# A change to a kernel

A Trainium2 kernel in Tile. Each change is traced through the code before it is run; then its result is given, and at the end why.

## The inputs

From the reference program:

~~~python
D_MODEL = 1024
BATCH = 1
SEQ = 2048
DEPTH = 1
D_INNER = 2 * D_MODEL
M_WIDTH = D_INNER // 2
M_HEADS = 4
M_DV = M_WIDTH // M_HEADS
M_DQK = M_DV // 2
M_QK = M_HEADS * M_DQK
M_CHUNK = 128
GATE_CAP = 15.0
S_WIDTH = D_INNER - M_WIDTH
S_HEADDIM = 64
S_HEADS = S_WIDTH // S_HEADDIM
S_GROUPS = 2
S_STATE = 128
S_CONV = 4
S_CHUNK = 128
S_CONV_CH = S_WIDTH + 2 * S_GROUPS * S_STATE
EPS = 1e-6
IN_SIZES = (M_QK, M_QK, M_WIDTH, M_HEADS, M_HEADS, M_WIDTH, M_WIDTH, S_WIDTH, S_CONV_CH, S_HEADS)
D_IN_PROJ = sum(IN_SIZES)
SPLIT_POINTS = tuple(int(p) for p in np.cumsum(IN_SIZES)[:-1])
kernel_name = "hymba_mlstm_ssd_parallel_heads"
_first_inputs = setup_inputs
~~~

The reference program's inputs, by name, type and shape:

~~~text
x: float32 [1, 2048, 1024]
norm_w: float32 [1, 1024]
w_in: float32 [1, 1024, 6680]
b_igate: float32 [1, 4]
b_fgate: float32 [1, 4]
conv_w: float32 [1, 1536, 4]
conv_b: float32 [1, 1536]
dt_bias: float32 [1, 16]
a_log: float32 [1, 16]
d_skip: float32 [1, 16]
mlstm_norm_w: float32 [1, 1024]
ssd_norm_w: float32 [1, 1024]
w_out: float32 [1, 2048, 1024]
final_norm_w: float32 [1024]
~~~

## The kernel

This version passes the check below.

~~~python
from contextlib import ExitStack
import concourse.bass as bass
import concourse.tile as tile
from concourse import mybir
from concourse._compat import with_exitstack
from concourse.masks import make_identity
F32 = mybir.dt.float32
F32R = mybir.dt.float32r
AF = mybir.ActivationFunctionType
ALU = mybir.AluOpType
PSUM = bass.MemoryType.PSUM
DRAM = bass.MemoryType.DRAM
P = 128
DM = 1024
KT = DM // P
SEQ = 2048
SEG = 512
NSEG = SEQ // SEG
NCH = SEG // P
NBLK = SEQ // P
MH = 4
DV = 256
SH = 16
SG = 2
HPG = SH // SG
HD = 64
GW = HPG * HD
CAP = 15.0
EPS = 1e-6
OFF_Q, OFF_K, OFF_V, OFF_I, OFF_O, OFF_ZM, OFF_ZS, OFF_X, OFF_DT = (
    0, 512, 1024, 2048, 2056, 3080, 4104, 5128, 6664)
OFF_B = OFF_X + 1024
OFF_C = OFF_B + 256
NG = 24
NEARLY = 4
NEG = -1.0e30
ONE = (DV * EPS) ** 0.5
LOG1P = [2.0 / (2 * i + 1) for i in range(8)]
PHASES = ["h0", "h1", "g0", "h2", "h3", "g1"]
def bc(ap, n):
    return ap.unsqueeze(len(ap.shape)).broadcast_to(list(ap.shape) + [n])
@with_exitstack
def hybrid_layer(ctx, tc, x, norm_w, w_in, b_igate, b_fgate, conv_w, conv_b, dt_bias,
                 a_log, d_skip, mlstm_norm_w, ssd_norm_w, w_out, final_norm_w, out):
    nc = tc.nc
    ctx.enter_context(tc.manual_schedule(engines={mybir.EngineType.PE}))
    x, out = x[0], out[0]
    w_in, w_out = w_in[0], w_out[0]
    dram = ctx.enter_context(tc.tile_pool(name="dram", bufs=1, space=DRAM))
    cst = ctx.enter_context(tc.tile_pool(name="cst", bufs=1))
    psp = ctx.enter_context(tc.tile_pool(name="psp", bufs=3, space=PSUM))
    psr = ctx.enter_context(tc.tile_pool(name="psr", bufs=5, space=PSUM))
    def pj_tile():
        return psp.tile([P, 512], F32, tag="pj", name="pj")
    def rc_tile():
        return psr.tile([P, 512], F32, tag="rc", name="rc")
    ident = cst.tile([P, P], F32, name="ident")
    make_identity(nc, ident)
    ones = cst.tile([P, P], F32, name="ones")
    nc.vector.memset(ones, 1.0)
    tri = cst.tile([P, P], F32, name="tri")
    nc.gpsimd.affine_select(out=tri, in_=ones, pattern=[[1, P]], compare_op=ALU.is_ge,
                            fill=0.0, base=0, channel_multiplier=-1)
    maskneg = cst.tile([P, P], F32, name="maskneg")
    nc.vector.tensor_scalar(maskneg, tri, -NEG, NEG, op0=ALU.mult, op1=ALU.add)
    mhalf = cst.tile([P, 1], F32, name="mhalf")
    nc.vector.memset(mhalf, -0.5)
    nwc = cst.tile([P, KT], F32, name="nwc")
    nc.sync.dma_start(nwc, norm_w[0].rearrange("(k p) -> p k", p=P))
    gbias = cst.tile([P, NG], F32, name="gbias")
    nc.sync.dma_start(gbias[:, 0:4], b_igate[0].partition_broadcast(P))
    nc.sync.dma_start(gbias[:, 4:8], b_fgate[0].partition_broadcast(P))
    nc.sync.dma_start(gbias[:, 8:24], dt_bias[0].partition_broadcast(P))
    abc = cst.tile([P, SH], F32, name="abc")
    nc.sync.dma_start(abc, a_log[0].partition_broadcast(P))
    nc.scalar.activation(abc, abc, AF.Exp)
    nc.vector.tensor_scalar_mul(abc, abc, -1.0)
    dcol = cst.tile([P, SG, HPG // 2], F32, name="dcol")
    for i in range(2):
        nc.sync.dma_start(dcol[i * HD:(i + 1) * HD],
                          d_skip[0].rearrange("(g r i) -> i g r", g=SG, i=2)[i].partition_broadcast(HD))
    rg = cst.tile([P, NBLK, SG], F32, name="rg")
    cw = cst.tile([P, 12, 4], F32, name="cw")
    nc.sync.dma_start(cw, conv_w[0].rearrange("(t p) k -> p t k", p=P))
    cb = cst.tile([P, 12], F32, name="cb")
    nc.sync.dma_start(cb, conv_b[0].rearrange("(t p) -> p t", p=P))
    nwo = cst.tile([P, 16], F32, name="nwo")
    nc.sync.dma_start(nwo[:, 0:8], mlstm_norm_w[0].rearrange("(t p) -> p t", p=P))
    nc.sync.dma_start(nwo[:, 8:16], ssd_norm_w[0].rearrange("(t p) -> p t", p=P))
    nc.vector.tensor_scalar_mul(nwo[:, 0:8], nwo[:, 0:8], float(DV) ** 0.5)
    halo = cst.tile([P, 12, 3], F32, name="halo")
    nc.vector.memset(halo, 0.0)
    mcar = cst.tile([MH, 1], F32, name="mcar")
    nc.vector.memset(mcar, 0.0)
    mixd = [[dram.tile([P, 2, SEG], F32, name=f"mixh{s}_{h}") for h in range(MH)]
            + [dram.tile([P, 4, SEG], F32, name=f"mixg{s}_{g}") for g in range(SG)]
            for s in range(NSEG)]
    mrowd = [dram.tile([2, MH, SEG], F32, name=f"mrow{s}") for s in range(NSEG)]
    arowd = [dram.tile([NCH, SH, P], F32, name=f"arow{s}") for s in range(NSEG)]
    yd = [dram.tile([P, 512], F32, name=f"yd{b}") for b in range(NEARLY)]
    w8p = ctx.enter_context(tc.tile_pool(name="w8p", bufs=12))
    rawp = ctx.enter_context(tc.tile_pool(name="rawp", bufs=3))
    def w8_tile(nm):
        return w8p.tile([P, 4, 512], F32R, tag="w8", name=nm)
    def load_block(cols):
        n = sum(c[1] for c in cols)
        hi, lo = [], []
        for hf in range(2):
            th, tl = w8_tile("whi"), w8_tile("wlo")
            for q in range(2):
                k0 = hf * 4 + q * 2
                raw = rawp.tile([P, 2, 512], F32, tag="raw", name="raw")
                o = 0
                for (c0, w) in cols:
                    nc.sync.dma_start(
                        raw[:, :, o:o + w],
                        w_in[k0 * P:(k0 + 2) * P, c0:c0 + w].rearrange("(k p) c -> p k c", p=P))
                    o += w
                nc.scalar.copy(th[:, 2 * q:2 * q + 2, :n], raw[:, :, :n])
                nc.vector.tensor_sub(tl[:, 2 * q:2 * q + 2, :n], raw[:, :, :n],
                                     th[:, 2 * q:2 * q + 2, :n].bitcast(F32))
            hi += [th[:, i, :] for i in range(4)]
            lo += [tl[:, i, :] for i in range(4)]
        return hi, lo
    work = ExitStack()
    pp = work.enter_context(tc.tile_pool(name="pp", bufs=1))
    def pt(shape, tag, bufs, nm=None, dt=F32):
        return pp.tile(shape, dt, tag=tag, name=nm or tag, bufs=bufs)
    S = {}
    clock = [0]
    due = []
    def later(n, fn):
        due.append((clock[0] + n, fn))
    def tick(n=1):
        clock[0] += n
        for t, fn in list(due):
            if t <= clock[0]:
                due.remove((t, fn))
                fn()
    def norm_chunk(s, c):
        r0 = s * SEG + c * P
        xt = rawp.tile([P, DM], F32, tag="raw", name="xt")
        nc.sync.dma_start(xt, x[r0:r0 + P, :])
        ss = pt([P, 2], "ss", 3)
        for i in range(2):
            jk = pt([P, 512], "jk", 1, dt=mybir.dt.bfloat16)
            nc.scalar.activation(jk, xt[:, i * 512:(i + 1) * 512], AF.Square,
                                 accum_out=ss[:, i:i + 1])
        rs = pt([P, 1], "rs", 3)
        nc.gpsimd.tensor_tensor(rs, ss[:, 0:1], ss[:, 1:2], op=ALU.add)
        nc.gpsimd.tensor_scalar(rs, rs, 1.0 / DM, EPS, op0=ALU.mult, op1=ALU.add)
        nc.gpsimd.tensor_tensor(rs, rs, mhalf, op=ALU.pow)
        nc.vector.tensor_scalar_mul(xt, xt, rs)
        S["x", s, c] = xt
    def norm_ahead(s, n):
        for c in range(n):
            norm_chunk(s, c)
            yield
    def prep_seg(s):
        hi = [w8_tile("hhi") for _ in range(2)]
        lo = [w8_tile("hlo") for _ in range(2)]
        S[s, "hi"] = [hi[k // 4][:, k % 4, :] for k in range(KT)]
        S[s, "lo"] = [lo[k // 4][:, k % 4, :] for k in range(KT)]
        for c in range(NCH):
            if ("x", s, c) not in S:
                norm_chunk(s, c)
            xt = S.pop(("x", s, c))
            for hf in range(2):
                ps = pj_tile()
                for i in range(4):
                    k = hf * 4 + i
                    nc.tensor.transpose(ps[:, i * P:(i + 1) * P], xt[:, k * P:(k + 1) * P], ident)
                d = slice(c * P, (c + 1) * P)
                for i in range(4):
                    k = hf * 4 + i
                    nc.scalar.activation(hi[hf][:, i, d], ps[:, i * P:(i + 1) * P], AF.Copy,
                                         scale=nwc[:, k:k + 1])
                    nc.vector.scalar_tensor_tensor(lo[hf][:, i, d], ps[:, i * P:(i + 1) * P],
                                                   nwc[:, k:k + 1], hi[hf][:, i, d].bitcast(F32),
                                                   op0=ALU.mult, op1=ALU.subtract)
            yield
    def ch_group(s, ps, W, col):
        hh, hl = S[s, "hi"], S[s, "lo"]
        whi, wlo = W
        c = slice(col, col + P)
        for k in range(KT):
            nc.tensor.matmul(ps, lhsT=whi[k][:, c], rhs=hh[k], start=(k == 0), stop=False)
            nc.tensor.matmul(ps, lhsT=whi[k][:, c], rhs=hl[k], start=False, stop=False)
            nc.tensor.matmul(ps, lhsT=wlo[k][:, c], rhs=hh[k], start=False, stop=(k == KT - 1))
            if k == KT // 2 - 1:
                yield
    def tk_group(s, ps, c, W, col, n):
        hh, hl = S[s, "hi"], S[s, "lo"]
        whi, wlo = W
        t = slice(c * P, (c + 1) * P)
        w = slice(col, col + n)
        for k in range(KT):
            nc.tensor.matmul(ps, lhsT=hh[k][:, t], rhs=whi[k][:, w], start=(k == 0), stop=False)
            nc.tensor.matmul(ps, lhsT=hh[k][:, t], rhs=wlo[k][:, w], start=False, stop=False)
            nc.tensor.matmul(ps, lhsT=hl[k][:, t], rhs=whi[k][:, w], start=False, stop=(k == KT - 1))
            if k == KT // 2 - 1 and n == 512:
                yield
    def gates(s, graw):
        y = pt([P, NCH, 20], "y", 1)
        li = pt([P, NCH, MH], "li", 1)
        th = pt([P, NCH, 8], "th", 1)
        nc.scalar.activation(th, graw[:, :, 0:8], AF.Tanh, scale=1.0 / CAP)
        nc.vector.tensor_scalar_mul(li, th[:, :, 0:4], CAP)
        nc.vector.tensor_scalar_mul(y[:, :, 0:4], th[:, :, 4:8], -CAP)
        nc.vector.tensor_copy(y[:, :, 4:20], graw[:, :, 8:24])
        yf = y.rearrange("p c n -> p (c n)")
        e = pt([P, NCH * 20], "ge", 1)
        nc.vector.scalar_tensor_tensor(e, yf, -1.0, yf, op0=ALU.mult, op1=ALU.max)
        nc.scalar.activation(e, e, AF.Exp, scale=-1.0)
        z = pt([P, NCH * 20], "gz", 1)
        nc.vector.tensor_scalar_add(z, e, 2.0)
        nc.vector.reciprocal(z, z)
        nc.vector.tensor_mul(z, z, e)
        z2 = pt([P, NCH * 20], "gz2", 1)
        nc.vector.tensor_mul(z2, z, z)
        pl = pt([P, NCH * 20], "gpl", 1)
        nc.vector.tensor_scalar_mul(pl, z2, LOG1P[7])
        for i in range(6, 0, -1):
            nc.vector.scalar_tensor_tensor(pl, pl, LOG1P[i], z2, op0=ALU.add, op1=ALU.mult)
        nc.vector.scalar_tensor_tensor(pl, pl, LOG1P[0], z, op0=ALU.add, op1=ALU.mult)
        sp = pt([P, NCH, 20], "sp", 2)
        nc.vector.scalar_tensor_tensor(sp.rearrange("p c n -> p (c n)"), yf, 0.0, pl,
                                       op0=ALU.max, op1=ALU.add)
        cs = pt([P, NCH, 20], "cs", 1)
        nc.vector.tensor_scalar_mul(cs[:, :, 0:4], sp[:, :, 0:4], -1.0)
        nc.vector.tensor_mul(cs[:, :, 4:20], sp[:, :, 4:20],
                             abc.unsqueeze(1).broadcast_to([P, NCH, SH]))
        yield
        ps = rc_tile()
        n = NCH * 20
        csf = cs.rearrange("p c n -> p (c n)")
        nc.tensor.matmul(ps[:, 0:n], lhsT=tri, rhs=csf, start=True, stop=True)
        nc.tensor.matmul(ps[:, 128:128 + n], lhsT=ones, rhs=csf, start=True, stop=True)
        cum = pt([P, NCH, 20], "cum", 2)
        nc.vector.tensor_copy(cum.rearrange("p c n -> p (c n)"), ps[:, 0:n])
        tot = pt([P, NCH, 20], "tot", 1)
        nc.vector.tensor_copy(tot.rearrange("p c n -> p (c n)"), ps[:, 128:128 + n])
        yield
        ps = rc_tile()
        for c in range(NCH):
            nc.tensor.transpose(ps[0:SH, c * P:(c + 1) * P], cum[:, c, 4:20], ident)
        aT = pt([SH, SEG], "bc", 5)
        nc.vector.tensor_copy(aT, ps[0:SH, :])
        nc.sync.dma_start(arowd[s].rearrange("c h l -> h c l"), aT.rearrange("h (c l) -> h c l", l=P))
        rows = []
        for src in (lambda c: cs[:, c, 0:4], lambda c: li[:, c, :], lambda c: cum[:, c, 0:4]):
            ps = rc_tile()
            for c in range(NCH):
                nc.tensor.transpose(ps[0:MH, c * P:(c + 1) * P], src(c), ident)
            t = pt([MH, SEG], "bc", 5)
            nc.vector.tensor_copy(t, ps[0:MH, :])
            rows.append(t)
        yield
        lfT, liT, bT = rows
        mp = pt([MH, NCH], "mp", 1)
        nc.vector.tensor_copy(mp[:, 0:1], mcar)
        nc.vector.tensor_tensor_scan(lfT, lfT, liT, mcar, op0=ALU.add, op1=ALU.max)
        mT = lfT
        nc.vector.tensor_copy(mp[:, 1:NCH], mT.rearrange("h (c l) -> h c l", l=P)[:, 0:NCH - 1, P - 1])
        nc.vector.tensor_copy(mcar, mT[:, SEG - 1:SEG])
        nc.vector.tensor_sub(bT, bT, mT)
        nc.sync.dma_start(mrowd[s][0], bT)
        nc.vector.tensor_tensor(liT.rearrange("h (c l) -> h c l", l=P),
                                bT.rearrange("h (c l) -> h c l", l=P), bc(mp, P), op=ALU.add)
        nc.scalar.activation(liT, liT, AF.Exp)
        nc.sync.dma_start(mrowd[s][1], liT)
        yield
        ps = rc_tile()
        for c in range(NCH):
            nc.tensor.transpose(ps[:, c * MH:(c + 1) * MH], mT[:, c * P:(c + 1) * P], ident[0:MH, 0:MH])
        emj = pt([P, NCH, MH], "emj", 2)
        nc.scalar.activation(emj.rearrange("p c h -> p (c h)"), ps[:, 0:NCH * MH], AF.Exp, scale=-2.0)
        nc.vector.tensor_scalar_mul(emj, emj, DV * EPS)
        u = pt([P, NCH, MH], "u", 2)
        nc.vector.tensor_sub(u, li, cum[:, :, 0:4])
        dend = pt([P, NCH, SH], "dend", 2)
        nc.vector.tensor_sub(dend, tot[:, :, 4:20], cum[:, :, 4:20])
        nc.scalar.activation(dend, dend, AF.Exp)
        nc.vector.tensor_mul(dend, dend, sp[:, :, 4:20])
        cdec = pt([P, NCH, SH], "cdec", 2)
        nc.scalar.activation(cdec, tot[:, :, 4:20], AF.Exp)
        S[s, "g"] = dict(sp=sp, cum=cum, emj=emj, u=u, dend=dend, cdec=cdec)
        yield
    def proj_head(s, h):
        qT = pt([P, SEG], "pa", 4, "qT")
        kT = pt([P, SEG], "pa", 4, "kT")
        v = pt([P, NCH, DV + 1], "p4", 6, "v")
        gt = pt([P, NCH, DV], "p4", 6, "gt")
        nc.gpsimd.memset(v[:, :, DV:DV + 1], ONE)
        S[s, h] = (qT, kT, v, gt)
        q0, v0 = (OFF_Q + h * P, P), (OFF_V + h * DV, DV)
        k0 = (OFF_K + h * P, P)
        def values(W):
            for c in range(0, NCH, 2):
                ps = pj_tile()
                for i in range(2):
                    yield from tk_group(s, ps[:, i * DV:(i + 1) * DV], c + i, W, 2 * P, DV)
                    if i == 0:
                        yield
                nc.scalar.copy(v[:, c:c + 2, 0:DV], ps.rearrange("p (a b) -> p a b", b=DV))
                yield
        def values_gates(W):
            graw = pt([P, NCH, NG], "graw", 1)
            for c in range(NCH):
                ps = pj_tile()
                n = DV + NG
                yield from tk_group(s, ps[:, 0:n], c, W, 0, n)
                nc.scalar.copy(v[:, c, 0:DV], ps[:, 0:DV])
                nc.vector.tensor_add(graw[:, c, :], ps[:, DV:n], gbias)
                if c == NCH - 1:
                    gq.append(gates(s, graw))
                yield
        def opens(W):
            for c in range(NCH):
                ps = pj_tile()
                yield from tk_group(s, ps, c, W, 0, 512)
                sg = pt([P, 512], "sg", 2)
                nc.scalar.activation(sg, ps, AF.Sigmoid)
                nc.vector.tensor_mul(gt[:, c, :], ps[:, DV:], sg[:, DV:])
                nc.gpsimd.tensor_mul(gt[:, c, :], gt[:, c, :], sg[:, 0:DV])
                yield
        def keys(W):
            for i, t in enumerate((qT, kT)):
                ps = pj_tile()
                yield from ch_group(s, ps, W, i * P)
                if i == 0:
                    nc.scalar.activation(t, ps, AF.Copy, scale=float(P) ** -0.5)
                else:
                    nc.scalar.copy(t, ps)
                yield
        ozm = [(OFF_O + h * DV, DV), (OFF_ZM + h * DV, DV)]
        if h == 0:
            yield from values_gates(load_block([v0, (OFF_I, 8), (OFF_DT, SH)]))
            yield from opens(load_block(ozm))
            yield from keys(load_block([q0, k0]))
        else:
            yield from opens(load_block(ozm))
            W = load_block([q0, k0, v0])
            yield from values(W)
            yield from keys(W)
    def proj_group(s, g):
        xs = [pt([P, 2, SEG], "p4", 6, "xs") for _ in range(2)]
        zg = [pt([P, 2, SEG], "p4", 6, "zg") for _ in range(2)]
        bT = pt([P, SEG], "pa", 4, "bT")
        cT = pt([P, SEG], "pa", 4, "cT")
        S[s, "s", g] = (xs, zg, bT, cT)
        def conv(W, jobs):
            for (i, t, dst) in jobs:
                ps = pj_tile()
                yield from ch_group(s, ps, W, i * P)
                raw = pt([P, SEG + 3], "cv", 2)
                nc.gpsimd.tensor_copy(raw[:, 0:3], halo[:, t, :])
                nc.scalar.copy(raw[:, 3:SEG + 3], ps)
                nc.gpsimd.tensor_copy(halo[:, t, :], raw[:, SEG:SEG + 3])
                nc.vector.tensor_scalar(dst, raw[:, 0:SEG], cw[:, t, 0:1], cb[:, t:t + 1],
                                        op0=ALU.mult, op1=ALU.add)
                for j in range(1, 4):
                    nc.vector.scalar_tensor_tensor(dst, raw[:, j:j + SEG], cw[:, t, j:j + 1], dst,
                                                   op0=ALU.mult, op1=ALU.add)
                sg = pt([P, 512], "sg", 2)
                nc.scalar.activation(sg, dst, AF.Sigmoid)
                nc.gpsimd.tensor_mul(dst, dst, sg)
                yield
        yield from conv(load_block([(OFF_X + g * GW, GW)]),
                        [(i, g * 4 + i, xs[i // 2][:, i % 2, :]) for i in range(4)])
        yield from conv(load_block([(OFF_B + g * P, P), (OFF_C + g * P, P)]),
                        [(0, 8 + g, bT), (1, 10 + g, cT)])
        W = load_block([(OFF_ZS + g * GW, GW)])
        for i in range(4):
            ps = pj_tile()
            yield from ch_group(s, ps, W, i * P)
            dst = zg[i // 2][:, i % 2, :]
            nc.scalar.activation(dst, ps, AF.Sigmoid)
            nc.vector.tensor_mul(dst, dst, ps)
            yield
    def rec_head(s, h):
        qT, kT, v, gt = S.pop((s, h))
        G = S[s, "g"]
        nn = DV + 1
        nm = pt([P, SEG], "bc", 5, "nm")
        nc.sync.dma_start(nm, mrowd[s][0, h].partition_broadcast(P))
        isc = pt([P, SEG], "bc", 5, "isc")
        nc.sync.dma_start(isc, mrowd[s][1, h].partition_broadcast(P))
        w = pt([P, NCH], "wt", 2)
        nc.vector.tensor_add(w, G["u"][:, :, h], nm.rearrange("p (c l) -> p c l", l=P)[:, :, P - 1])
        nc.scalar.activation(w, w, AF.Exp)
        E = pt([P, SEG], "bc", 5, "E")
        for c in range(NCH):
            d = slice(c * P, (c + 1) * P)
            nc.vector.scalar_tensor_tensor(E[:, d], nm[:, d], G["u"][:, c, h:h + 1], maskneg,
                                           op0=ALU.add, op1=ALU.min)
        nc.scalar.activation(E, E, AF.Exp)
        qp = pt([P, SEG], "t2", 7, "qp")
        nc.vector.tensor_mul(qp, qT, isc)
        L = {}
        def scores(c):
            d = slice(c * P, (c + 1) * P)
            ps = rc_tile()
            nc.tensor.matmul(ps[:, 0:P], lhsT=kT[:, d], rhs=qT[:, d], start=True, stop=True)
            nc.tensor.transpose(ps[:, P:2 * P], kT[:, d], ident)
            st = pt([P, P], "sm", 6, "st")
            nc.vector.tensor_mul(st, ps[:, 0:P], E[:, d])
            kw = pt([P, P], "sm", 6, "kw")
            nc.scalar.activation(kw, ps[:, P:2 * P], AF.Copy, scale=w[:, c:c + 1])
            L["s", c] = (st, kw)
        def memory(c):
            d = slice(c * P, (c + 1) * P)
            st, kw = L.pop(("s", c))
            C = S.get(("C", h))
            nps = rc_tile()
            nc.tensor.matmul(nps[:, 0:nn], lhsT=st, rhs=v[:, c, :], start=True, stop=C is None)
            if C is not None:
                nc.tensor.matmul(nps[:, 0:nn], lhsT=qp[:, d], rhs=C, start=False, stop=True)
            cps = rc_tile()
            nc.tensor.matmul(cps[:, 0:nn], lhsT=kw, rhs=v[:, c, :], start=True, stop=True)
            if C is None:
                C = S["C", h] = pt([P, nn], f"C{h}", 1, "C")
                nc.vector.tensor_copy(C, cps[:, 0:nn])
            else:
                nc.vector.scalar_tensor_tensor(C, C, isc[:, c * P + P - 1:c * P + P], cps[:, 0:nn],
                                               op0=ALU.mult, op1=ALU.add)
            dn = pt([P, 1], "dn", 3)
            nc.vector.tensor_copy(dn, nps[:, DV:nn])
            nc.vector.scalar_tensor_tensor(dn, dn, dn, G["emj"][:, c, h:h + 1],
                                           op0=ALU.mult, op1=ALU.max)
            jk = pt([P, 512], "jk", 1, dt=mybir.dt.bfloat16)
            sq = pt([P, 1], "sq", 3)
            nc.scalar.activation(jk[:, 0:DV], nps[:, 0:DV], AF.Square, accum_out=sq)
            nc.gpsimd.tensor_tensor(sq, dn, sq, op=ALU.add)
            nc.gpsimd.tensor_tensor(sq, sq, mhalf, op=ALU.pow)
            mx = pt([P, DV], "mx", 2)
            nc.vector.scalar_tensor_tensor(mx, nps[:, 0:DV], sq, gt[:, c, :], op0=ALU.mult, op1=ALU.mult)
            L["m", c] = mx
        def turn(c):
            mx = L.pop(("m", c))
            if c % 2 == 0:
                L["t"] = rc_tile()
            mps = L["t"]
            mv = mps.rearrange("p (a c l) -> p a c l", a=2, c=2)
            for i in range(2):
                nc.tensor.transpose(mv[:, i, c % 2, :], mx[:, i * P:(i + 1) * P], ident)
            if c % 2 == 1:
                ms = pt([P, 512], "ms", 2)
                nc.scalar.copy(ms, mps)
                nc.sync.dma_start(mixd[s][h][:, :, (c - 1) * P:(c + 1) * P],
                                  ms.rearrange("p (a t) -> p a t", a=2))
        yield
        scores(0)
        yield
        for c in range(NCH):
            memory(c)
            later(3, lambda c=c: turn(c))
            if c + 1 < NCH:
                scores(c + 1)
            yield
    def rec_group(s, g):
        xs, zg, bT, cT = S.pop((s, "s", g))
        G = S[s, "g"]
        hs = slice(g * HPG, (g + 1) * HPG)
        ws = slice(4 + g * HPG, 4 + (g + 1) * HPG)
        v3 = "p (r e) -> p r e"
        L = {}
        def decay(c):
            E = pt([P, HPG, P], "e4", 2, "E")
            nc.sync.dma_start(E, arowd[s][c, hs, :].partition_broadcast(P))
            nc.gpsimd.tensor_tensor(E, E, bc(G["cum"][:, c, ws], P), op=ALU.subtract)
            nc.vector.tensor_scalar_min(E, E, 0.0)
            nc.scalar.activation(E, E, AF.Exp)
            L["E", c] = E
            ea = pt([P, 4, P], "bc", 5, "ea")
            for i in range(2):
                nc.sync.dma_start(ea[i * HD:(i + 1) * HD],
                                  arowd[s][c, g * HPG + i:(g + 1) * HPG:2, :].partition_broadcast(HD))
            nc.scalar.activation(ea, ea, AF.Exp)
            L["ea", c] = ea
        def tokens(c):
            d = slice(c * P, (c + 1) * P)
            cps = rc_tile()
            nc.tensor.matmul(cps[:, 0:P], lhsT=bT[:, d], rhs=cT[:, d], start=True, stop=True)
            nc.tensor.transpose(cps[:, P:2 * P], bT[:, d], ident)
            xps = rc_tile()
            for i in range(4):
                nc.tensor.transpose(xps[:, i * P:(i + 1) * P], xs[i // 2][:, i % 2, d], ident)
            xdt = pt([P, GW], "t2", 7, "xdt")
            nc.vector.tensor_tensor(xdt.rearrange(v3, e=HD), xps.rearrange(v3, e=HD),
                                    bc(G["sp"][:, c, ws], HD), op=ALU.mult)
            bt = pt([P, P], "sm", 6, "bt")
            nc.scalar.copy(bt, cps[:, P:2 * P])
            cbm = pt([P, P], "sm", 6, "cbm")
            nc.vector.tensor_mul(cbm, cps[:, 0:P], tri)
            xw = pt([P, GW], "t2", 7, "xw")
            nc.vector.tensor_tensor(xw.rearrange(v3, e=HD), xps.rearrange(v3, e=HD),
                                    bc(G["dend"][:, c, hs], HD), op=ALU.mult)
            E = L["E", c]
            nc.vector.tensor_mul(E, E, cbm.unsqueeze(1).broadcast_to([P, HPG, P]))
            L["a", c] = (bt, xdt, xw)
        def states(c):
            d = slice(c * P, (c + 1) * P)
            bt, xdt, xw = L["a", c]
            ea = L.pop(("ea", c))
            t1 = pt([P, 4, P], "t2", 7, "t1")
            H = S.get(("H", g))
            if H is not None:
                ops = rc_tile()
                for i in range(4):
                    nc.tensor.matmul(ops[:, i * P:(i + 1) * P], lhsT=H[:, i * P:(i + 1) * P],
                                     rhs=cT[:, d], start=True, stop=True)
                nc.vector.tensor_mul(t1, ops.rearrange("p (a l) -> p a l", l=P), ea)
                for i in range(4):
                    nc.vector.scalar_tensor_tensor(t1[:, i, :], xs[i // 2][:, i % 2, d],
                                                   dcol[:, g, i:i + 1], t1[:, i, :],
                                                   op0=ALU.mult, op1=ALU.add)
            else:
                for i in range(4):
                    nc.vector.tensor_scalar_mul(t1[:, i, :], xs[i // 2][:, i % 2, d], dcol[:, g, i:i + 1])
            sps = rc_tile()
            nc.tensor.matmul(sps, lhsT=bt, rhs=xw, start=True, stop=True)
            if H is None:
                H = S["H", g] = pt([P, GW], f"H{g}", 1, "H")
                nc.vector.tensor_copy(H, sps)
            else:
                nc.gpsimd.tensor_tensor(H.rearrange(v3, e=HD), H.rearrange(v3, e=HD),
                                        bc(G["cdec"][:, c, hs], HD), op=ALU.mult)
                nc.vector.tensor_add(H, H, sps)
            L["t1", c] = t1
        def outs(c):
            bt, xdt, xw = L.pop(("a", c))
            E = L.pop(("E", c))
            y = L.pop(("t1", c))
            yps = rc_tile()
            for r in range(HPG):
                o = (r % 2) * HD
                nc.tensor.matmul(yps[o:o + HD, (r // 2) * P:(r // 2 + 1) * P],
                                 lhsT=xdt[:, r * HD:(r + 1) * HD], rhs=E[:, r, :],
                                 start=True, stop=True, tile_position=(0, o))
            nc.vector.tensor_add(y, yps.rearrange("p (a l) -> p a l", l=P), y)
            ms = pt([P, 4, P], "ms", 2)
            for i in range(2):
                nc.vector.tensor_mul(ms[:, 2 * i:2 * i + 2, :], y[:, 2 * i:2 * i + 2, :],
                                     zg[i][:, :, c * P:(c + 1) * P])
            nc.sync.dma_start(mixd[s][MH + g][:, :, c * P:(c + 1) * P], ms)
            nc.scalar.activation(y, ms, AF.Square)
            nc.gpsimd.tensor_add(y[:, 0:2, :], y[:, 0:2, :], y[:, 2:4, :])
            q = pt([P, P], "sm", 6, "q")
            nc.gpsimd.tensor_add(q, y[:, 0, :], y[:, 1, :])
            L["q", c] = q
        def turn(c):
            q = L.pop(("q", c))
            ps = rc_tile()
            nc.tensor.matmul(ps[:, 0:1], lhsT=q, rhs=ones[:, 0:1], start=True, stop=True)
            r = rg[:, s * NCH + c, g:g + 1]
            nc.vector.tensor_scalar(r, ps[:, 0:1], 1.0 / GW, EPS, op0=ALU.mult, op1=ALU.add)
            nc.gpsimd.tensor_tensor(r, r, mhalf, op=ALU.pow)
        decay(0)
        yield
        tokens(0)
        yield
        for c in range(NCH):
            states(c)
            if c + 1 < NCH:
                decay(c + 1)
            yield
            outs(c)
            later(5, lambda c=c: turn(c))
            if c + 1 < NCH:
                tokens(c + 1)
            yield
    def proj(s, ph):
        return proj_head(s, int(ph[1])) if ph[0] == "h" else proj_group(s, int(ph[1]))
    def rec(s, ph):
        return rec_head(s, int(ph[1])) if ph[0] == "h" else rec_group(s, int(ph[1]))
    def chain(*gs):
        for g in gs:
            yield from g
    gq = []
    def step(q):
        while q:
            try:
                next(q[0])
                return
            except StopIteration:
                q.pop(0)
    def weave(a, n, prev, nrec, hooks=(), n0=0, r0=0):
        done = 0
        for i, _ in enumerate(a):
            tick()
            if i in hooks:
                step(gq)
            if i < n0:
                want = (i + 1) * r0 // n0
            else:
                want = r0 + ((i + 1 - n0) * (nrec - r0)) // (n - n0)
            while prev is not None and done < want:
                next(prev, None)
                done += 1
        if prev is not None:
            for _ in prev:
                pass
    NSLOT = {"h": 16, "g": 20}
    NREC = {"h": 5, "g": 9}
    def mesh(a, n, b, at):
        for i, _ in enumerate(a):
            if i in at:
                next(b, None)
            yield
        for _ in b:
            pass
    for _ in prep_seg(0):
        pass
    prev, nrec = None, 0
    for s in range(NSEG):
        for ph in PHASES:
            a, n = proj(s, ph), NSLOT[ph[0]]
            hooks = (4, 7, 9, 11, 13) if ph == PHASES[0] else ()
            if ph == PHASES[-1] and s + 1 < NSEG:
                a = mesh(a, n, prep_seg(s + 1), (14, 15, 16, 18))
            weave(a, n, prev, nrec, hooks)
            while gq:
                step(gq)
            prev, nrec = rec(s, ph), NREC[ph[0]]
            next(prev)
    wo = {}
    def load_out(n, q, alloc):
        th, tl = alloc("wohi"), alloc("wolo")
        for j in range(2):
            raw = rawp.tile([P, 2, 512], F32, tag="raw", name="raw")
            k0 = q * 4 + j * 2
            nc.sync.dma_start(raw, w_out[k0 * P:(k0 + 2) * P, n * 512:(n + 1) * 512]
                              .rearrange("(k p) c -> p k c", p=P))
            for m in range(2):
                t = 2 * j + m
                sc = nwo[:, k0 + m:k0 + m + 1]
                nc.scalar.activation(th[:, t, :], raw[:, m, :], AF.Copy, scale=sc)
                nc.vector.scalar_tensor_tensor(tl[:, t, :], raw[:, m, :], sc, th[:, t, :].bitcast(F32),
                                               op0=ALU.mult, op1=ALU.subtract)
        wo[q, n] = (th, tl)
    def load_mix(b, halves, alloc):
        s, c = b // NCH, b % NCH
        d = slice(c * P, (c + 1) * P)
        mh, ml = alloc("mh"), alloc("ml")
        for i, m in enumerate(halves):
            if i == 0:
                for h in range(MH):
                    nc.sync.dma_start(m[:, 2 * h:2 * h + 2, :], mixd[s][h][:, :, d])
            else:
                for g in range(SG):
                    nc.sync.dma_start(m[:, 4 * g:4 * g + 4, :], mixd[s][MH + g][:, :, d])
            w = slice(i * 8, (i + 1) * 8)
            nc.scalar.copy(mh[:, w, :], m)
            nc.vector.tensor_sub(ml[:, w, :], m, mh[:, w, :].bitcast(F32))
        return mh, ml
    def out_half(b, n, mh, ml, xt):
        for (k0, k1, g) in ((0, 8, None), (8, 12, 0), (12, 16, 1)):
            ps = pj_tile()
            for k in range(k0, k1):
                wh, wl = (t[:, k % 4, :] for t in wo[k // 4, n])
                nc.tensor.matmul(ps, lhsT=mh[:, k, :], rhs=wh, start=(k == k0), stop=False)
                nc.tensor.matmul(ps, lhsT=mh[:, k, :], rhs=wl, start=False, stop=False)
                nc.tensor.matmul(ps, lhsT=ml[:, k, :], rhs=wh, start=False, stop=(k == k1 - 1))
            if g is None:
                nc.vector.tensor_add(xt, ps, xt)
            else:
                nc.vector.scalar_tensor_tensor(xt, ps, rg[:, b, g:g + 1], xt, op0=ALU.mult, op1=ALU.add)
            yield
    def raw_half(nm):
        return rawp.tile([P, 8, P], F32, tag="raw", name=nm)
    def w8_mix(nm):
        return w8p.tile([P, 16, P], F32R, tag="w8", name=nm)
    def early(b, alloc):
        mh, ml = load_mix(b, [raw_half("mt") for _ in range(2)], alloc)
        xt = rawp.tile([P, 512], F32, tag="raw", name="xe")
        nc.sync.dma_start(xt, x[b * P:(b + 1) * P, 0:512])
        for _ in out_half(b, 0, mh, ml, xt):
            yield
        nc.sync.dma_start(yd[b], xt)
    next(prev)
    for q in range(4):
        load_out(0, q, w8_tile)
        next(prev)
        tick(2)
    for _ in chain(early(0, w8_mix), early(1, w8_mix)):
        next(prev, None)
        tick(2)
    for _ in prev:
        tick(2)
    tick(9)
    work.close()
    fin = ctx.enter_context(tc.tile_pool(name="fin", bufs=1))
    def fw8_tile(nm):
        return fin.tile([P, 4, 512], F32R, tag="fw8", name=nm, bufs=8)
    def fin_mix(nm):
        return fin.tile([P, 16, P], F32R, tag=nm, name=nm)
    for b in range(2, NEARLY):
        for _ in early(b, w8_mix if b % 2 else fin_mix):
            pass
        for q in range(2 * b - 4, 2 * b - 2):
            load_out(1, q, fw8_tile)
    fwbc = fin.tile([P, DM], F32, name="fwbc")
    nc.sync.dma_start(fwbc, final_norm_w.partition_broadcast(P))
    for b in range(NBLK):
        xt = rawp.tile([P, DM], F32, tag="raw", name="fx")
        if b < NEARLY:
            nc.sync.dma_start(xt[:, 0:512], yd[b])
            nc.sync.dma_start(xt[:, 512:], x[b * P:(b + 1) * P, 512:])
        else:
            nc.sync.dma_start(xt, x[b * P:(b + 1) * P, :])
        mt = [fin.tile([P, 8, P], F32, tag="mt", name="mt", bufs=2) for _ in range(2)]
        mh, ml = load_mix(b, mt, w8_mix if b % 2 else fin_mix)
        sq = fin.tile([P, 2], F32, tag="fsq", name="fsq", bufs=2)
        for n in range(2):
            cs = slice(n * 512, (n + 1) * 512)
            if n == 1 or b >= NEARLY:
                for _ in out_half(b, n, mh, ml, xt[:, cs]):
                    pass
            jk = fin.tile([P, 512], mybir.dt.bfloat16, tag="fjk", name="fjk", bufs=1)
            nc.scalar.activation(jk, xt[:, cs], AF.Square, accum_out=sq[:, n:n + 1])
        rs = fin.tile([P, 1], F32, tag="frs", name="frs", bufs=2)
        nc.gpsimd.tensor_tensor(rs, sq[:, 0:1], sq[:, 1:2], op=ALU.add)
        nc.gpsimd.tensor_scalar(rs, rs, 1.0 / DM, EPS, op0=ALU.mult, op1=ALU.add)
        nc.gpsimd.tensor_tensor(rs, rs, mhalf, op=ALU.pow)
        nc.vector.scalar_tensor_tensor(xt, xt, rs, fwbc, op0=ALU.mult, op1=ALU.mult)
        nc.sync.dma_start(out[b * P:(b + 1) * P, :], xt)
_INS = ['x', 'norm_w', 'w_in', 'b_igate', 'b_fgate', 'conv_w', 'conv_b', 'dt_bias', 'a_log',
        'd_skip', 'mlstm_norm_w', 'ssd_norm_w', 'w_out', 'final_norm_w']
def kernel(**inputs):
    import numpy as np
    import concourse.bacc as bacc
    from concourse.bass_utils import run_bass_kernel_spmd
    nc = bacc.Bacc("TRN2", target_bir_lowering=False, num_devices=1)
    arrays, args = {}, []
    for name in _INS:
        a = np.ascontiguousarray(inputs[name])
        arrays[f"in_{name}"] = a
        args.append(nc.dram_tensor(f"in_{name}", a.shape, mybir.dt.from_np(a.dtype),
                                   kind="ExternalInput").ap())
    args.append(nc.dram_tensor("out_0", (1, SEQ, DM), F32, kind="ExternalOutput").ap())
    with tile.TileContext(nc) as tc:
        hybrid_layer(tc, *args)
    r = run_bass_kernel_spmd(nc, [arrays], core_ids=[0])
    return r.results[0]["out_0"]
~~~

## The check

Each version is built for the chip and then run in the instruction-level simulator with its race detector on. The run must end, and the outputs must be finite and agree with the reference within bounds. A version can fail by a data race, a semaphore race, a deadlock, NaN or inf, wrong values, a read of memory that it has not written, or a refusal by the build. The simulator fills memory that was never written with NaN and refuses most reads of bytes that still belong to an earlier tile. Tile gives a tile its slot at its first write; tiles of one tag take their slots in the order in which the code first writes them, while other ready work may be reordered; a deadlock over slots is found when the kernel is built.

## Change 1, to the kernel above

~~~diff
--- before.py
+++ after.py
@@ -66,32 +66,33 @@
     mhalf = cst.tile([P, 1], F32, name="mhalf")
     nc.vector.memset(mhalf, -0.5)
     nwc = cst.tile([P, KT], F32, name="nwc")
-    nc.sync.dma_start(nwc, norm_w[0].rearrange("(k p) -> p k", p=P))
     gbias = cst.tile([P, NG], F32, name="gbias")
-    nc.sync.dma_start(gbias[:, 0:4], b_igate[0].partition_broadcast(P))
-    nc.sync.dma_start(gbias[:, 4:8], b_fgate[0].partition_broadcast(P))
-    nc.sync.dma_start(gbias[:, 8:24], dt_bias[0].partition_broadcast(P))
     abc = cst.tile([P, SH], F32, name="abc")
-    nc.sync.dma_start(abc, a_log[0].partition_broadcast(P))
-    nc.scalar.activation(abc, abc, AF.Exp)
-    nc.vector.tensor_scalar_mul(abc, abc, -1.0)
     dcol = cst.tile([P, SG, HPG // 2], F32, name="dcol")
-    for i in range(2):
-        nc.sync.dma_start(dcol[i * HD:(i + 1) * HD],
-                          d_skip[0].rearrange("(g r i) -> i g r", g=SG, i=2)[i].partition_broadcast(HD))
     rg = cst.tile([P, NBLK, SG], F32, name="rg")
     cw = cst.tile([P, 12, 4], F32, name="cw")
-    nc.sync.dma_start(cw, conv_w[0].rearrange("(t p) k -> p t k", p=P))
     cb = cst.tile([P, 12], F32, name="cb")
-    nc.sync.dma_start(cb, conv_b[0].rearrange("(t p) -> p t", p=P))
     nwo = cst.tile([P, 16], F32, name="nwo")
-    nc.sync.dma_start(nwo[:, 0:8], mlstm_norm_w[0].rearrange("(t p) -> p t", p=P))
-    nc.sync.dma_start(nwo[:, 8:16], ssd_norm_w[0].rearrange("(t p) -> p t", p=P))
-    nc.vector.tensor_scalar_mul(nwo[:, 0:8], nwo[:, 0:8], float(DV) ** 0.5)
     halo = cst.tile([P, 12, 3], F32, name="halo")
     nc.vector.memset(halo, 0.0)
     mcar = cst.tile([MH, 1], F32, name="mcar")
     nc.vector.memset(mcar, 0.0)
+    nc.scalar.dma_start(nwc, norm_w[0].rearrange("(k p) -> p k", p=P))
+    def load_consts():
+        nc.scalar.dma_start(gbias[:, 0:4], b_igate[0].partition_broadcast(P))
+        nc.scalar.dma_start(gbias[:, 4:8], b_fgate[0].partition_broadcast(P))
+        nc.scalar.dma_start(gbias[:, 8:24], dt_bias[0].partition_broadcast(P))
+        nc.scalar.dma_start(abc, a_log[0].partition_broadcast(P))
+        nc.scalar.activation(abc, abc, AF.Exp)
+        nc.vector.tensor_scalar_mul(abc, abc, -1.0)
+        for i in range(2):
+            nc.scalar.dma_start(dcol[i * HD:(i + 1) * HD],
+                                d_skip[0].rearrange("(g r i) -> i g r", g=SG, i=2)[i].partition_broadcast(HD))
+        nc.scalar.dma_start(cw, conv_w[0].rearrange("(t p) k -> p t k", p=P))
+        nc.scalar.dma_start(cb, conv_b[0].rearrange("(t p) -> p t", p=P))
+        nc.scalar.dma_start(nwo[:, 0:8], mlstm_norm_w[0].rearrange("(t p) -> p t", p=P))
+        nc.scalar.dma_start(nwo[:, 8:16], ssd_norm_w[0].rearrange("(t p) -> p t", p=P))
+        nc.vector.tensor_scalar_mul(nwo[:, 0:8], nwo[:, 0:8], float(DV) ** 0.5)
     mixd = [[dram.tile([P, 2, SEG], F32, name=f"mixh{s}_{h}") for h in range(MH)]
             + [dram.tile([P, 4, SEG], F32, name=f"mixg{s}_{g}") for g in range(SG)]
             for s in range(NSEG)]
@@ -139,28 +140,25 @@
                 fn()
     def norm_chunk(s, c):
         r0 = s * SEG + c * P
-        xt = rawp.tile([P, DM], F32, tag="raw", name="xt")
+        xt = pt([P, DM], "p4", 6, "xt") if s == 0 else rawp.tile([P, DM], F32, tag="raw", name="xt")
         nc.sync.dma_start(xt, x[r0:r0 + P, :])
-        ss = pt([P, 2], "ss", 3)
-        for i in range(2):
-            jk = pt([P, 512], "jk", 1, dt=mybir.dt.bfloat16)
-            nc.scalar.activation(jk, xt[:, i * 512:(i + 1) * 512], AF.Square,
-                                 accum_out=ss[:, i:i + 1])
+        ss = pt([P, 1], "ss", 3)
+        jk = pt([P, DM], "jk", 1, dt=mybir.dt.bfloat16)
+        nc.scalar.activation(jk, xt, AF.Square, accum_out=ss)
         rs = pt([P, 1], "rs", 3)
-        nc.gpsimd.tensor_tensor(rs, ss[:, 0:1], ss[:, 1:2], op=ALU.add)
-        nc.gpsimd.tensor_scalar(rs, rs, 1.0 / DM, EPS, op0=ALU.mult, op1=ALU.add)
+        nc.gpsimd.tensor_scalar(rs, ss, 1.0 / DM, EPS, op0=ALU.mult, op1=ALU.add)
         nc.gpsimd.tensor_tensor(rs, rs, mhalf, op=ALU.pow)
         nc.vector.tensor_scalar_mul(xt, xt, rs)
         S["x", s, c] = xt
-    def norm_ahead(s, n):
-        for c in range(n):
-            norm_chunk(s, c)
-            yield
     def prep_seg(s):
         hi = [w8_tile("hhi") for _ in range(2)]
         lo = [w8_tile("hlo") for _ in range(2)]
         S[s, "hi"] = [hi[k // 4][:, k % 4, :] for k in range(KT)]
         S[s, "lo"] = [lo[k // 4][:, k % 4, :] for k in range(KT)]
+        if s > 0:
+            for c in range(NCH - 1):
+                norm_chunk(s, c)
+                yield
         for c in range(NCH):
             if ("x", s, c) not in S:
                 norm_chunk(s, c)
@@ -238,7 +236,7 @@
         nc.tensor.matmul(ps[:, 128:128 + n], lhsT=ones, rhs=csf, start=True, stop=True)
         cum = pt([P, NCH, 20], "cum", 2)
         nc.vector.tensor_copy(cum.rearrange("p c n -> p (c n)"), ps[:, 0:n])
-        tot = pt([P, NCH, 20], "tot", 1)
+        tot = pt([P, NCH, 20], "gpl", 1, "tot")
         nc.vector.tensor_copy(tot.rearrange("p c n -> p (c n)"), ps[:, 128:128 + n])
         yield
         ps = rc_tile()
@@ -428,7 +426,7 @@
             nc.vector.tensor_copy(dn, nps[:, DV:nn])
             nc.vector.scalar_tensor_tensor(dn, dn, dn, G["emj"][:, c, h:h + 1],
                                            op0=ALU.mult, op1=ALU.max)
-            jk = pt([P, 512], "jk", 1, dt=mybir.dt.bfloat16)
+            jk = pt([P, DM], "jk", 1, dt=mybir.dt.bfloat16)
             sq = pt([P, 1], "sq", 3)
             nc.scalar.activation(jk[:, 0:DV], nps[:, 0:DV], AF.Square, accum_out=sq)
             nc.gpsimd.tensor_tensor(sq, dn, sq, op=ALU.add)
@@ -605,30 +603,35 @@
     NREC = {"h": 5, "g": 9}
     def mesh(a, n, b, at):
         for i, _ in enumerate(a):
-            if i in at:
+            for _ in range(at.count(i)):
                 next(b, None)
             yield
         for _ in b:
             pass
-    for _ in prep_seg(0):
-        pass
+    for c in range(NCH):
+        norm_chunk(0, c)
+    p0 = prep_seg(0)
+    next(p0)
+    load_consts()
     prev, nrec = None, 0
     for s in range(NSEG):
         for ph in PHASES:
             a, n = proj(s, ph), NSLOT[ph[0]]
             hooks = (4, 7, 9, 11, 13) if ph == PHASES[0] else ()
+            if (s, ph) == (0, PHASES[0]):
+                a = mesh(chain((None for _ in range(1)), a), n, p0, (0, 1, 2))
             if ph == PHASES[-1] and s + 1 < NSEG:
-                a = mesh(a, n, prep_seg(s + 1), (14, 15, 16, 18))
+                a = mesh(a, n, prep_seg(s + 1), (12, 12, 13, 15, 16, 17, 18))
             weave(a, n, prev, nrec, hooks)
             while gq:
                 step(gq)
             prev, nrec = rec(s, ph), NREC[ph[0]]
             next(prev)
     wo = {}
-    def load_out(n, q, alloc):
+    def load_out(n, q, alloc, stage):
         th, tl = alloc("wohi"), alloc("wolo")
         for j in range(2):
-            raw = rawp.tile([P, 2, 512], F32, tag="raw", name="raw")
+            raw = stage()
             k0 = q * 4 + j * 2
             nc.sync.dma_start(raw, w_out[k0 * P:(k0 + 2) * P, n * 512:(n + 1) * 512]
                               .rearrange("(k p) c -> p k c", p=P))
@@ -671,19 +674,25 @@
         return rawp.tile([P, 8, P], F32, tag="raw", name=nm)
     def w8_mix(nm):
         return w8p.tile([P, 16, P], F32R, tag="w8", name=nm)
-    def early(b, alloc):
-        mh, ml = load_mix(b, [raw_half("mt") for _ in range(2)], alloc)
-        xt = rawp.tile([P, 512], F32, tag="raw", name="xe")
+    def raw_tile():
+        return rawp.tile([P, 2, 512], F32, tag="raw", name="raw")
+    def raw_x():
+        return rawp.tile([P, 512], F32, tag="raw", name="xe")
+    def work_x():
+        return pt([P, 512], "t2", 7, "xe")
+    def early(b, xtile):
+        mh, ml = load_mix(b, [raw_half("mt") for _ in range(2)], w8_mix)
+        xt = xtile()
         nc.sync.dma_start(xt, x[b * P:(b + 1) * P, 0:512])
         for _ in out_half(b, 0, mh, ml, xt):
             yield
         nc.sync.dma_start(yd[b], xt)
     next(prev)
     for q in range(4):
-        load_out(0, q, w8_tile)
+        load_out(0, q, w8_tile, raw_tile)
         next(prev)
         tick(2)
-    for _ in chain(early(0, w8_mix), early(1, w8_mix)):
+    for _ in chain(*(early(b, work_x) for b in range(3))):
         next(prev, None)
         tick(2)
     for _ in prev:
@@ -693,13 +702,12 @@
     fin = ctx.enter_context(tc.tile_pool(name="fin", bufs=1))
     def fw8_tile(nm):
         return fin.tile([P, 4, 512], F32R, tag="fw8", name=nm, bufs=8)
-    def fin_mix(nm):
-        return fin.tile([P, 16, P], F32R, tag=nm, name=nm)
-    for b in range(2, NEARLY):
-        for _ in early(b, w8_mix if b % 2 else fin_mix):
-            pass
-        for q in range(2 * b - 4, 2 * b - 2):
-            load_out(1, q, fw8_tile)
+    def fraw_tile():
+        return fin.tile([P, 2, 512], F32, tag="fraw", name="fraw", bufs=2)
+    for q in range(4):
+        load_out(1, q, fw8_tile, fraw_tile)
+    for _ in early(3, raw_x):
+        pass
     fwbc = fin.tile([P, DM], F32, name="fwbc")
     nc.sync.dma_start(fwbc, final_norm_w.partition_broadcast(P))
     for b in range(NBLK):
@@ -709,8 +717,8 @@
             nc.sync.dma_start(xt[:, 512:], x[b * P:(b + 1) * P, 512:])
         else:
             nc.sync.dma_start(xt, x[b * P:(b + 1) * P, :])
-        mt = [fin.tile([P, 8, P], F32, tag="mt", name="mt", bufs=2) for _ in range(2)]
-        mh, ml = load_mix(b, mt, w8_mix if b % 2 else fin_mix)
+        mt = [fin.tile([P, 8, P], F32, tag="mt", name="mt", bufs=4) for _ in range(2)]
+        mh, ml = load_mix(b, mt, w8_mix)
         sq = fin.tile([P, 2], F32, tag="fsq", name="fsq", bufs=2)
         for n in range(2):
             cs = slice(n * 512, (n + 1) * 512)
~~~

### Trace

1. Hunks in order.
 - Constants: the DMAs move to `nc.scalar` and, except for `nwc`, into `load_consts()`.
 - `norm_chunk`: for s == 0, `xt` moves from tag "raw" to "p4" (6 slots). One Square covers 1024 columns, `ss` is [P,1], and "jk" grows to 2 KiB. `norm_ahead` is removed.
 - `prep_seg`: for s > 0, three norms each yield first.
 - `gates`: `tot` takes tag "gpl", bufs 1. `rec_head`: `jk` is [P, DM].
 - `mesh`: uses `at.count(i)`. `prep_seg(0)` becomes `p0`, woven into the first head; later `at` is (12,12,13,15,16,17,18).
 - Output: `load_out` gains `stage`. Early blocks 0-2 run with `xe` in "t2", block 3 with "raw". `fin_mix` goes, "fraw" (2) arrives, and "mt" has 4.

2. Constants: is anything read before it is written? `nwc` is loaded before `next(p0)`, its first reader. `load_consts()` is called before the phase loop. Its readers are `gbias` in `values_gates`, `abc` in `gates`, `cw`/`cb` in `proj_group`, `dcol` in `states` and `nwo` in `load_out`, all emitted inside or after that loop. `abc` is loaded, Exp'd and negated in that order inside the function, and `nwo` is scaled after its load. The DMA page lists ACT as an HWDGE issuer for plain copies; none of these casts or accumulates. Tile tracks each tile dependency. Closed.

3. Norm for s = 0. `nc.scalar.activation(jk, xt, AF.Square, accum_out=ss)` sums all 1024 values, so `rs = ss/DM + EPS` equals the former two-part sum. Four `xt` of 4096 bytes fit "p4" slots of 4128 bytes. They are first written before any other p4 tile. Head 0 then takes `v` and `gt` as fifth and sixth; head 1 takes the slots of xt0 and xt1, which are free once their transposes have run. Group 0 needs four more: xt2, xt3, then head 0's pair, which `rec_head(0, 0)` releases while head 1 is projected. Six suffice.

4. Does the first head read `hi`/`lo` columns not yet written? `next(p0)` writes chunk 0 and first-writes all four hi/lo tiles.
 - i=0 is the `None` item; after it p0 writes chunk 1.
 - i=1: `load_block`, then `tk_group` c=0; n = 280, so no half yield. Then p0 writes chunk 2.
 - i=2: c=1, then chunk 3.
 - i=3: c=2. i=4: c=3.
 Every c reads columns written at least one item earlier. `opens` and `keys` come later, `ch_group` needing all 512 columns. PE order is the code order, so no group precedes its transposes. Closed.

5. Does the shift break the gate hooks? `gq.append(gates(...))` now happens at i=4, and `weave` calls `step(gq)` at i=4 after the item is produced, so the queue is not empty. `gates` has five yields against hooks 4, 7, 9, 11, 13; `while gq: step(gq)` drains the rest. There are 17 items instead of 16, but `prev` is None in that phase, so `want` drives nothing.

6. `tot` on "gpl" with one slot: `pl`'s last reader writes `sp`, which precedes `cs`, the matmuls and the copy into `tot`. `tot`'s readers (`dend`, `cdec`) end the same `gates` call, before the next segment's `pl`. No cycle.

7. Later segments. `proj_group` items are 0-7 for X, 8-11 for B/C, 12-19 for z. At i=12 the z `load_block` is emitted before `next(b)`, so its four raw tiles precede xt0 and xt1. At i=13, xt2. Three raw slots are then held. At i=15 chunk 0 is transposed, freeing xt0's slot; chunks 1 and 2 follow at 16 and 17; at 18 `norm_chunk(s, 3)` takes a freed slot. There are seven counts for seven yields. No `load_block` falls between 12 and the end of the phase, so none waits behind the held raw slots. In w8, live tiles at 15 are the old hi/lo (4) and z (4); the B/C four ended at i=11, so the new hi/lo have slots. Closed.

8. Space while `pp` is open, taking 32-byte rounding. w8 12 x 8192 = 98304. raw 3 x 4096 = 12288. cst: four 512-byte tiles plus 896 = 2944.
 pp: p4 6 x 4128 = 24768; t2 14336; bc 10240; pa 8192; e4 8192; C 4224; cv 4160; sg, H, ms 4096 each = 12288; sm 3072; mx 2048; jk 2048. That is 93568. Gate tiles: y, ge, gz, gz2, gpl, cs 1920; sp, cum 1280; li, th 192; emj, u 256; dend, cdec 1024; mp 32; graw 384 = 5088. ss, rs, dn, sq, wt: 448. pp = 99104.
 Total 212640, against 208 KiB = 212992 from the Trainium skill's SBUF page. It fits by a few hundred bytes at most, and giving up `tot`'s own 320 bytes helps. The page gives that figure as approximate, so a small risk stays.
 After `work.close()`: fw8 65536 + fraw 8192 + fwbc 4096 + mt 16384 + fjk 1024 + fsq 64 + frs 64 = 95360, less than pp's 99104. Closed.

9. "t2" with `xe`: could seven slots cycle? First-write order: xdt0 xw0 t1_0 xdt1 xw1 t1_1 xdt2 xw2 xe0 t1_2 xdt3 xw3 t1_3 xe1 xe2. Each tile has a slot at the latest when all tiles seven or more places back are released: for xe0 these are xdt0 and xw0 (last read in `outs(0)` and `states(0)`), t1_2 adds t1_0 (`outs(0)`), xdt3 adds xdt1 and t1_3 adds xdt2's predecessor t1_1 (`outs(1)`), xe1 adds xdt2 (`outs(2)`). All those readers are emitted, PE ones included, before the waiter. xe2 likewise.

10. Correction to step 9: t1_3 is thirteenth and seven back is t1_1, simply; the release in `outs(1)` stands.

11. Output operands. `wo[q, 0]` holds 8 w8 slots; `w8_mix` uses two per block, leaving four, or two blocks in flight. Each pair is freed by its block's matmuls, emitted before the third block needs it. In the final loop the n=1 half reads `wo[q, 1]`, loaded through "fw8" (8 tiles for 8). Blocks 0-3 read `mixd[0]` and `rg[:, b, :]`, both finished in segment 0. `yd[0..3]` are all written: three by the chain, one by `early(3, raw_x)`, each generator run to its end. `xe` of block 2 is in `pp` and its DMA is emitted before `work.close()`. The raw demand per early block is two, within three.

12. Forecast. No wrong order, unwritten read or slot cycle was found. The riskiest new access is head 0 reading `hh[k][:, t]` while `p0` is still filling hi/lo, closed by `at = (0, 1, 2)` behind the `None` item. The residual risk is the thin SBUF margin.

Verdict before the run: it passes the check (chance of passing: 88 in 100).

### Result

The version passed the check.

## Why change 1 passed

A near version deadlocked:

~~~text
DeadlockException: Deadlock detected!
Tile E_3746 (needed by I-3747, InstDMACopy from kernel.py::468) is waiting for a slot of tag 'e4' of pool 'pp' (bufs=2); all of that tag's slots are held by E_3386, E_3568.
Tile raw_3100 (needed by I-3101, InstDMACopy from kernel.py::116) is waiting for a slot of tag 'raw' (without tag= or offset=, a tile's tag is its name) of pool 'rawp' (bufs=3); all of that tag's slots are held by xt_3009, xt_3031, xt_3066.
Tile cv_4680 (needed by I-4681, InstTensorCopy from kernel.py::355) is waiting for a slot of tag 'cv' (without tag= or offset=, a tile's tag is its name) of pool 'pp' (bufs=2); all of that tag's slots are held by cv_4596, cv_4637.
[cut]
~~~

From that version to this one:

~~~diff
--- before.py
+++ after.py
@@ -604,5 +604,5 @@
     def mesh(a, n, b, at):
         for i, _ in enumerate(a):
-            if i in at:
+            for _ in range(at.count(i)):
                 next(b, None)
             yield
@@ -622,5 +622,5 @@
                 a = mesh(chain((None for _ in range(1)), a), n, p0, (0, 1, 2))
             if ph == PHASES[-1] and s + 1 < NSEG:
-                a = mesh(a, n, prep_seg(s + 1), (9, 10, 11, 14, 15, 16, 18))
+                a = mesh(a, n, prep_seg(s + 1), (12, 12, 13, 15, 16, 17, 18))
             weave(a, n, prev, nrec, hooks)
             while gq:
~~~

The tightest place is tag "raw" with three slots. In `proj_group`, X takes items 0-7, B/C 8-11 and z 12-19. The z `load_block` runs while item 12 is being produced and writes four raw tiles.

In the near version, `at` (9, 10, 11, 14, ...) ran three `norm_chunk` calls after items 9, 10 and 11. Each `xt` keeps its slot until its transposes, the first of which are written at item 14. The message agrees: `raw_3100` waits and all slots are held by `xt_3009`, `xt_3031`, `xt_3066`. PE is under `manual_schedule`, so the z matmuls of items 12-14 stand ahead of those transposes. The matmuls need the weights, the weights need a raw slot, and the slots need the transposes. That closes the cycle. The "e4" and "cv" waits are likely downstream; the message is cut.

This version uses (12, 12, 13, 15, 16, 17, 18). `mesh` calls `next(b, None)` only after item 12 has come, so all four z raw tiles are first written before xt0. Their readers, a copy and a subtraction, wait for no transpose. Chunk 0's transposes at item 15 then free a slot before xt3 at 18. `at.count(i)` makes the doubled 12 count twice; `if i in at` would step once.

The deciding rule, slots taken in first-write order against a fixed PE order, comes from the description of the check, the code and the message.

On a chip. No chip run of this version is shown, and a pass in the simulator leaves that open.

The trace in hindsight. The forecast was right. Step 7 decided it: "its four raw tiles precede xt0 and xt1" is exactly what the near version lacked. Two details of step 11 are false. "both finished in segment 0": `rec(0, "g1")` only runs `decay(0)` there; the rest is woven into segment 1's first head, and `later(5, ...)` carries its last `rg` writes into the second, still long before the output. "The raw demand per early block is two, within three": block 3 uses `raw_x`, so two halves plus `xe` make three, which still fits. Step 8's sums recount to 212640 and 95360. The pass settles its doubt about the thin margin for this builder. Step 12 named head 0's hi/lo reads as riskiest; the near run shows that the raw slots were a place that could break.

To carry over. When prefetched tiles share a tag with a weight-staging load and can hold all of its slots, list first writes in code order and check that no staging load falls between the prefetches and the fixed-order PE work that releases them.
